# A change to a kernel

A Trainium2 kernel in Tile. Each change is traced through the code before it is run; then its result is given, and at the end why.

## The inputs

From the reference program:

~~~python
D_MODEL = 1024
BATCH = 1
SEQ = 512
DEPTH = 2
GRID_W = 64
PLE_DIM = 256
AB_WIDTH = D_MODEL // 2
NA_HEADS = 8
NA_HEAD_DIM = AB_WIDTH // NA_HEADS
NA_WIN_ROWS = 8
NA_WIN_COLS = 16
S5_GROUP = 16
S5_GROUPS = AB_WIDTH // S5_GROUP
S5_STATE = 64
RET_HEADS = 4
RET_QK_DIM = D_MODEL // RET_HEADS
RET_V_DIM = 2 * RET_QK_DIM
RET_CHUNK = 128
ROPE_BASE = 10000.0
D_FF = 2816
CONV_W = 3
N_EVEN = (DEPTH + 1) // 2
N_ODD = DEPTH // 2
EPS = 1e-6
kernel_name = 'hybrid_natten_s5_retnet_encoder'
F32 = jnp.float32
~~~

The reference program's inputs, by name, type and shape:

~~~text
x: float32 [1, 512, 1024]
p: float32 [2, 1, 512, 256]
ab_norm: float32 [1, 1024]
ab_w_in: float32 [1, 1024, 2048]
na_rpb: float32 [1, 8, 15, 31]
s5_lambda_re: float32 [1, 2, 32, 64]
s5_lambda_im: float32 [1, 2, 32, 64]
s5_log_dt: float32 [1, 2, 32]
s5_b_re: float32 [1, 2, 32, 64, 16]
s5_b_im: float32 [1, 2, 32, 64, 16]
s5_c_re: float32 [1, 2, 32, 16, 64]
s5_c_im: float32 [1, 2, 32, 16, 64]
s5_d: float32 [1, 512]
s5_w_glu: float32 [1, 512, 512]
s5_b_glu: float32 [1, 512]
ab_w_out: float32 [1, 1024, 1024]
ret_norm: float32 [1, 1024]
ret_w_in: float32 [1, 1024, 6144]
ret_decay: float32 [1, 2, 4]
ret_w_out: float32 [1, 2048, 1024]
ffn_norm: float32 [2, 1024]
ffn_w_up: float32 [2, 1024, 5632]
ffn_conv_w: float32 [2, 3, 5632]
ffn_conv_b: float32 [2, 5632]
ffn_w_down: float32 [2, 2816, 1024]
ple_norm: float32 [2, 1024]
ple_w_gate: float32 [2, 1024, 1024]
ple_w_proj: float32 [2, 256, 1024]
final_norm: float32 [1024]
~~~

## The kernel

This version passes the check below. Parts that the changes do not touch are left out, as marked.

~~~python
from contextlib import ExitStack
import concourse.bass as bass
import concourse.tile as tile
from concourse import mybir
from concourse._compat import with_exitstack
F32 = mybir.dt.float32
F32R = mybir.dt.float32r
ACTF = mybir.ActivationFunctionType
ALU = mybir.AluOpType
AX = mybir.AxisListType
D = 1024
S = 512
KD = D // 128
FF = 2816
KF = FF // 128
EPS = 1e-6
PI = 3.1415925
TWO_PI = 6.283185307179586
C1 = 6.28125
C2 = 0.0019350051879882812
C3 = TWO_PI - C1 - C2
MAGIC = 12582912.0
V_NORM = {"ab": 0, "ret": 8, "ffn0": 16, "ffn1": 24, "ple0": 32, "ple1": 40, "fin": 48}
V_BGLU = 56
V_DEC = 60
V_CW = 68
V_CB = V_CW + 264
V_LRE = V_CB + 88
V_LIM = V_LRE + 32
V_LDT = V_LIM + 32
NV = V_LDT + 32
NT = 53
RAW_BUFS = 3
SPLIT_BUFS = 4
DMA_AHEAD = 6
SPLIT_AHEAD = 3
GLU_AT = 10
FILL = (0,) + (1,) * 11
W2_K = (0, 0, 0, 1, 1, 2, 2, 2)
W2_A = (1, 1, 1, 1, 1, 1, 1, 1, 0, 0, 0, 0, 0)
CARRY_A = (0, 0, 0, 0, 0, 0, 0, 0, 1, 1, 1, 1, 1)
LOCAL_V = (1, 2, 2, 2)
CARRY_F = (1, 1, 0, 0, 0)
HELD = 5
LAG = 3
HOLD = 2
W1_AT = 4
SQ_LAG = 1
DO_X = (0, 0, 0, 6, 6, 6, 6, 6)
DO_W = 6
PLE_POOL = 3
NOLAG = 7
@with_exitstack
def trunk_kernel(ctx, tc, xn, xp, pT, wts, vec, s5bc, ddiag, bias, cs, dst, ident, out):
    nc = tc.nc
    pe, act, dve, pool = nc.tensor, nc.scalar, nc.vector, nc.gpsimd
    n_chunks = wts.shape[0]
    const = ctx.enter_context(tc.tile_pool(name="const", bufs=1))
    wraw = ctx.enter_context(tc.tile_pool(name="wraw", bufs=RAW_BUFS))
    wspl = ctx.enter_context(tc.tile_pool(name="wspl", bufs=SPLIT_BUFS))
    tp = ctx.enter_context(tc.tile_pool(name="act", bufs=NT))
    pp = ctx.enter_context(tc.tile_pool(name="ps", bufs=8, space=bass.MemoryType.PSUM))
    dp = ctx.enter_context(tc.tile_pool(name="scr", bufs=1, space=bass.MemoryType.DRAM))
    seq = [0]
    extra = [None]
    def T(dt=F32, shape=(128, 512), special=False):
        seq[0] += 1
        if special and extra[0] is not None:
            return extra[0].tile(list(shape), dt, name=f"e{seq[0]}", tag="e")
        return tp.tile(list(shape), dt, name=f"t{seq[0]}", tag="t")
    def PS():
        seq[0] += 1
        return pp.tile([128, 512], F32, name=f"ps{seq[0]}", tag="ps")
    def f(ap):
        return ap.bitcast(F32) if ap.dtype == F32R else ap
    raws, parts, late = {}, {}, []
    st = {"dma": 0, "split": 0, "pos": 0, "cur": -1}
    def w_dma(upto):
        while st["dma"] <= min(upto, n_chunks - 1):
            c = st["dma"]
            raws[c] = wraw.tile([128, 1024], F32, name=f"wr{c}", tag="wr")
            if c > 0:
                nc.sync.dma_start(out=raws[c], in_=wts[c])
            st["dma"] += 1
    def w_split(upto):
        if upto >= n_chunks:
            while late:
                late.pop(0)()
        while st["split"] <= min(upto, n_chunks - 1):
            w_split1(st["split"])
    def w_split1(c):
        w_dma(c)
        raw = raws.pop(c)
        h = wspl.tile([128, 1024], F32R, name=f"wh{c}", tag="wh")
        l = wspl.tile([128, 1024], F32R, name=f"wl{c}", tag="wl")
        act.activation(out=h, in_=raw, func=ACTF.Copy)
        if c < 4:
            dve.tensor_tensor(out=l, in0=raw, in1=f(h), op=ALU.subtract)
        else:
            late.append(lambda: dve.tensor_tensor(out=l, in0=raw, in1=f(h), op=ALU.subtract))
            if len(late) > 1:
                late.pop(0)()
        parts[c] = (h, l)
        st["split"] += 1
        w_dma(c + RAW_BUFS)
    def weights(n=1):
        c, o = divmod(st["pos"], 8)
        if c != st["cur"]:
            st["cur"] = c
            parts.pop(c - 1, None)
            w_split(c + SPLIT_AHEAD)
        st["pos"] += n
        h, l = parts[c]
        return h[:, 128 * o:128 * (o + n)], l[:, 128 * o:128 * (o + n)]
    def mm3(ps, lhs, rhs, start, stop):
        pe.matmul(out=ps, lhsT=lhs[1], rhs=rhs[0], start=start, stop=False)
        pe.matmul(out=ps, lhsT=lhs[0], rhs=rhs[0], start=False, stop=False)
        pe.matmul(out=ps, lhsT=lhs[0], rhs=rhs[1], start=False, stop=stop)
    def proj(xs):
        ps = PS()
        for k, x in enumerate(xs):
            mm3(ps, weights(), x, k == 0, k == len(xs) - 1)
        return ps
    def proj2(xs):
        pss = [PS(), PS()]
        ws = [[weights() for _ in range(KD)]]
        c = st["cur"]
        w_split(c + 1)
        h, l = parts[c + 1]
        ws.append([(h[:, 128 * k:128 * k + 128], l[:, 128 * k:128 * k + 128]) for k in range(KD)])
        order = [(i, k) for i in range(2) for k in range(KD - HOLD)]
        order += [(i, k) for k in range(KD - HOLD, KD) for i in range(2)]
        for i, k in order:
            mm3(pss[i], ws[i][k], xs[k], k == 0, k == KD - 1)
        weights(8)
        return pss
    def tt(eng, out, a, b, op):
        eng.tensor_tensor(out=out, in0=a, in1=b, op=op)
    def split(src, scale=None, low=None, special=False):
        h, l = T(F32R, special=special), T(F32R, special=special)
        low = low or dve
        if scale is None:
            act.activation(out=h, in_=src, func=ACTF.Copy)
            low.tensor_tensor(out=l, in0=src, in1=f(h), op=ALU.subtract)
        else:
            act.activation(out=h, in_=src, func=ACTF.Copy, scale=scale)
            dve.scalar_tensor_tensor(out=l, in0=src, scalar=scale, in1=f(h), op0=ALU.mult, op1=ALU.subtract)
        return h, l
    ones = const.tile([128, 128], F32, name="ones")
    mhalf = const.tile([128, 4], F32, name="mhalf")
    vecs = const.tile([128, NV], F32, name="vecs")
    idn = const.tile([128, 128], F32, name="idn")
    nvec = const.tile([128, KD], F32, name="nvec")
    def vcol(i):
        return vecs[:, i:i + 1]
    class SumSq:
        def __init__(self, eng=None):
            self.slow = self.quick = self.last = None
            self.eng = eng or pool
        def add(self, x, fast=False, last=False, sq=False):
            t = T()
            if fast or last:
# ... lines 163 to 165 left out
                elif self.quick is None:
                    self.quick = t
                else:
                    tt(dve, self.quick, self.quick, t, ALU.add)
            else:
                if sq:
                    act.activation(out=t, in_=x, func=ACTF.Square)
                else:
                    tt(pool, t, x, x, ALU.mult)
                if self.slow is None:
                    self.slow = t
                else:
                    tt(self.eng, self.slow, self.slow, t, ALU.add)
        def parts(self):
            p = [t for t in (self.slow, self.quick) if t is not None]
            if len(p) == 2:
                tt(dve, p[0], p[0], p[1], ALU.add)
            return p[:1] + ([self.last] if self.last is not None else [])
    nrm = ctx.enter_context(tc.tile_pool(name="nrm", bufs=2))
    def rsqrt(r, v, half):
        tt(pool, r, v, half, ALU.pow)
        tt(dve, v, v, r, ALU.mult)
        tt(dve, v, v, r, ALU.mult)
        dve.tensor_scalar(v, v, -0.5, 1.5, ALU.mult, ALU.add)
        tt(dve, r, r, v, ALU.mult)
    class Rstd:
        def __init__(self, ss, n):
            ps = PS()
            parts = ss.parts()
            for j in range(4):
                for i, t in enumerate(parts):
                    pe.matmul(out=ps[:, j:j + 1], lhsT=t[:, 128 * j:128 * j + 128], rhs=ones[:, 0:1],
                              start=i == 0, stop=i == len(parts) - 1)
            r = nrm.tile([128, 4], F32, name=f"r{seq[0]}", tag="r")
            v = nrm.tile([128, 4], F32, name=f"v{seq[0]}", tag="v")
            dve.tensor_scalar(v, ps[:, 0:4], 1.0 / n, EPS, ALU.mult, ALU.add)
            rsqrt(r, v, mhalf)
            self.col = r
        def spread(self):
            pr = PS()
            for j in range(4):
                pe.transpose(out=pr[:, 128 * j:128 * j + 128], in_=self.col[:, j:j + 1].to_broadcast([128, 128]),
                             identity=idn)
            self.row = T()
            act.activation(out=self.row, in_=pr, func=ACTF.Copy)
    def norm_in(x, key, k):
        return split(x, scale=vcol(V_NORM[key] + k))
    class Next:
        def __init__(self, key, fast=(KD - 2, KD - 1)):
            self.key, self.ss, self.xg, self.x, self.late = key, SumSq(), [], [], []
            self.fast = fast
        def push(self, x):
            k = len(self.x)
            self.x.append(x)
            if self.key == "fin":
                act.activation(out=self.full[:, k], in_=x, func=ACTF.Copy, scale=vcol(V_NORM["fin"] + k))
            else:
                h, l = T(F32R), T(F32R)
                g = vcol(V_NORM[self.key] + k)
                act.activation(out=h, in_=x, func=ACTF.Copy, scale=g)
                self.xg.append((h, l))
                self.late.append(lambda: dve.scalar_tensor_tensor(
                    out=l, in0=x, scalar=g, in1=f(h), op0=ALU.mult, op1=ALU.subtract))
                while len(self.late) > (1 if k < NOLAG else 0):
                    self.late.pop(0)()
            self.ss.add(x, fast=k in self.fast, last=k == KD - 1 and self.key == "fin")
    pj_scr = dp.tile([2, KD, 128, 512], F32, name="pj_scr")
    def mixer0():
        ph = ExitStack()
        sp = ph.enter_context(tc.tile_pool(name="m0", bufs=1))
        XV = sp.tile([128, 2, 64, 32], F32, name="XV")
        Tm = sp.tile([128, 32, 128], F32, name="Tm")
        U = sp.tile([128, 32, 64], F32, name="U")
        u_scr = dp.tile([4, 128, 8, 8, 8], F32, name="u_scr")
        k_scr = dp.tile([16, 32, 15, 16], F32, name="k_scr")
# ... lines 241 to 243 left out
        nc.sync.dma_start(out=nvec, in_=vec[:, 0:KD])
        nc.sync.dma_start(out=raws[0][:, 0:512], in_=wts[0][:, 0:512])
        nc.sync.dma_start(out=xt[1], in_=xp[1])
        nc.sync.dma_start(out=raws[0][:, 512:1024], in_=wts[0][:, 512:1024])
        svec = sp.tile([128, 96], F32, name="svec")
        nc.sync.dma_start(out=svec, in_=vec[:, V_LRE:V_LRE + 96])
# ... lines 250 to 263 left out
        dve.memset(ones, 1.0)
        act.activation(out=mhalf, in_=ones[:, 0:4], func=ACTF.Copy, scale=-0.5)
        bre, bim, cre, cim = braw
        sm = {}
        def small(name, n=32):
            sm[name] = sp.tile([128, n], F32, name="sm_" + name)
            return sm[name]
        def ts(o, a, s1, s2=None, op0=ALU.mult, op1=None):
            if s2 is None:
                dve.tensor_scalar(o, a, s1, None, op0)
            else:
                dve.tensor_scalar(o, a, s1, s2, op0, op1)
        pwr = sp.tile([128, 9, 32], F32, name="pwr")
        pwi = sp.tile([128, 9, 32], F32, name="pwi")
        p1r = sp.tile([128, 32, 8], F32, name="p1r")
        p1i = sp.tile([128, 32, 8], F32, name="p1i")
        p2r = sp.tile([128, 8, 32], F32, name="p2r")
        p2i = sp.tile([128, 8, 32], F32, name="p2i")
        MA = sp.tile([128, 2, 32], F32, name="MA")
        MB = sp.tile([128, 2, 32], F32, name="MB")
        ta, tb = small("ta", 128), small("tb", 128)
        todo = []
        def q(fn, *a, **kw):
            todo.append(lambda: fn(*a, **kw))
        def do(n):
            while todo and n > 0:
                todo.pop(0)()
                n -= 1
        def prep_small():
# ... lines 293 to 329 left out
            for have in (1, 2, 4):
# ... lines 331 to 341 left out
                q(tt, dve, pwi[:, 1 + have:1 + have + n, :], x, y, ALU.add)
            lo, hi = slice(0, 64), slice(64, 128)
            for src, a, b in ((pwr, p1r, p2r), (pwi, p1i, p2i)):
                av = a.rearrange("p g j -> p j g")
# ... lines 346 to 352 left out
        def v16(t):
            return t.rearrange("p (g h) -> p g h", h=16)
        def prep_b():
            fr = sm["fr"].rearrange("p (g o) -> p g o", o=1).to_broadcast([128, 32, 16])
            fi = sm["fi"].rearrange("p (g o) -> p g o", o=1).to_broadcast([128, 32, 16])
            for name, x, y, op in (("r", bre, bim, ALU.subtract), ("i", bim, bre, ALU.add)):
                bb[name] = T()
                t1 = T()
                tt(dve, v16(bb[name]), v16(x), fr, ALU.mult)
                tt(dve, v16(t1), v16(y), fi, ALU.mult)
                tt(dve, bb[name], bb[name], t1, op)
# ... lines 364 to 379 left out
        w1pre = {}
        def outer(eng, q, pr, pi, br, bi, op, order="j h"):
            gs = slice(4 * q, 4 * q + 4)
            hj = order == "h j"
            sh = [128, 4, 16, 8] if hj else [128, 4, 8, 16]
            def pw(t):
                if hj:
                    return t[:, gs, :].rearrange("p g (o j) -> p g o j", o=1).to_broadcast(sh)
                return t[:, :, gs].rearrange("p j (g o) -> p g j o", o=1).to_broadcast(sh)
            def bc(t):
                if hj:
                    return v16(t)[:, gs, :].rearrange("p g (h o) -> p g h o", o=1).to_broadcast(sh)
                return v16(t)[:, gs, :].rearrange("p g (o h) -> p g o h", o=1).to_broadcast(sh)
            a, b = T(), T()
            av, bv = (t.rearrange("p (g x y) -> p g x y", g=4, x=sh[2]) for t in (a, b))
            tt(eng, av, pw(pr), bc(br), ALU.mult)
            tt(eng, bv, pw(pi), bc(bi), ALU.mult)
            tt(eng, a, a, b, op)
            return a
        def prep_w1(q, c):
            eng = dve
            if c == "r":
                w1pre[c, q] = outer(eng, q, p1r, p1i, bb["r"], bb["i"], ALU.subtract, "h j")
            else:
                w1pre[c, q] = outer(eng, q, p1r, p1i, bb["i"], bb["r"], ALU.add, "h j")
        def trans_w1(q, c):
            src = w1pre.pop((c, q))
            ps = PS()
            for g in range(4):
                pe.transpose(out=ps[:, 128 * g:128 * g + 128], in_=src[:, 128 * g:128 * g + 128], identity=idn)
            w1t[c, q] = T()
            act.activation(out=w1t[c, q], in_=ps, func=ACTF.Copy)
        w2 = {}
        def prep_w2(q, c):
            eng = dve
            if c == "r":
                w2[c, q] = outer(eng, q, p2r, p2i, cre, cim, ALU.add)
            else:
                w2[c, q] = outer(eng, q, p2r, p2i, cim, cre, ALU.subtract)
        def strips(q):
            ps = PS()
            for n, c in enumerate(("r", "i")):
                for i in range(4):
                    g = 4 * q + i
                    pe.matmul(out=ps[32 * i:32 * i + 32, 0:128],
                              lhsT=bb[c, g // 16][:, g % 16].rearrange("p d h -> p (d h)"),
                              rhs=w2[c, q][:, 128 * i:128 * i + 128], start=n == 0, stop=n == 1)
            act.activation(out=Tm[:, q, :], in_=ps[:, 0:128], func=ACTF.Copy)
        def strips0():
            ps = PS()
            for b in range(4):
                bs = slice(128 * b, 128 * b + 128)
                pe.matmul(out=ps[:, bs], lhsT=bb["r"][:, bs], rhs=cre[:, bs], start=True, stop=False)
                pe.matmul(out=ps[:, bs], lhsT=bb["i"][:, bs], rhs=cim[:, bs], start=False, stop=True)
            t = T()
            tt(dve, t, ps, ddg, ALU.add)
            tv = t.rearrange("p (b g n) -> p b g n", b=4, n=16)
            kv = k_scr.rearrange("h (b g) l n -> h b g l n", g=8)
            for g in range(8):
                nc.sync.dma_start(out=kv[:, :, g, 7, :], in_=tv[16 * g:16 * g + 16, :, g, :])
        def toeplitz():
            kv = k_scr.rearrange("h (q i) l n -> i h q (l n)", i=4)
            for i in range(4):
                nc.sync.dma_start(out=kv[i, :, :, 128:240], in_=Tm[32 * i:32 * i + 16, 0:8, 0:112])
                nc.sync.dma_start(out=kv[i, :, :, 0:112], in_=Tm[32 * i + 16:32 * i + 32, 0:8, 16:128])
            ks = k_scr.rearrange("h g l n -> h g (l n)")
            for j in range(8):
                nc.sync.dma_start(out=Tm[j::8], in_=ks[:, :, 16 * (7 - j):16 * (7 - j) + 128])
        ss = SumSq(dve)
        xg = []
        raw = raws.pop(0)
        h = wspl.tile([128, 1024], F32R, name="wh0", tag="wh")
        l = wspl.tile([128, 1024], F32R, name="wl0", tag="wl")
# ... lines 453 to 457 left out
        for k in range(KD):
            xg.append(split(xt[k], scale=nvec[:, k:k + 1]))
            do(DO_X[k])
            if k < 2:
                p = slice(512 * k, 512 * k + 512)
                act.activation(out=h[:, p], in_=raw[:, p], func=ACTF.Copy)
                dve.tensor_tensor(out=l[:, p], in0=raw[:, p], in1=f(h[:, p]), op=ALU.subtract)
            if k == W1_AT:
                w_split(1)
            if k >= SQ_LAG:
                ss.add(xt[k - SQ_LAG], sq=True)
        for k in range(KD - SQ_LAG, KD):
            ss.add(xt[k], sq=True)
        up = []
        def u_out(m):
            t = T()
            tt(dve, t.rearrange("p (j r c) -> p j r c", j=8, r=8),
               up[m].rearrange("p (c j r) -> p j r c", c=8, j=8),
               rr.rearrange("p (c j r) -> p j r c", c=8, j=8), ALU.mult)
            nc.sync.dma_start(out=u_scr[m].rearrange("p j r c -> p (j r c)"), in_=t)
            nc.sync.dma_start(out=U[:, 8 * m:8 * m + 8, :], in_=u_scr[m].rearrange("(g h) j r c -> (h j) g (r c)", h=16))
# ... lines 479 to 495 left out
        def states(c, b):
            ps = PS()
            pw = ps.rearrange("p (c g) -> p g c", g=8)
            for i in range(8):
                g = 8 * b + i
                pe.matmul(out=pw[:, i, :],
                          lhsT=w1t["ri"[c], g // 4][:, 128 * (g % 4):128 * (g % 4) + 128],
                          rhs=U[:, g, :], start=True, stop=True)
            pv = ps.rearrange("p (c g) -> p c g", g=8)
            act.activation(out=XV[0:64, c, :, 8 * b:8 * b + 8], in_=pv[0:64], func=ACTF.Copy)
            act.activation(out=XV[64:128, c, ::-1, 8 * b:8 * b + 8], in_=pv[64:128], func=ACTF.Copy)
        def after_trans(q):
            trans_w1(q, "r")
            trans_w1(q, "i")
            if q % 2 == 1:
                states(0, q // 2)
                states(1, q // 2)
        w2_at, st_at = [0], [0]
        def next_w2(n):
            for _ in range(n):
                if w2_at[0] < 16:
                    prep_w2(w2_at[0] // 2, "ri"[w2_at[0] % 2])
                    w2_at[0] += 1
        def next_strips():
            if st_at[0] < 8 and ("i", st_at[0]) in w2:
                strips(st_at[0])
                st_at[0] += 1
                if st_at[0] == 8:
                    toeplitz()
        X5 = XV.rearrange("p c (s j) g -> p c s j g", j=8)
        work = {"local": [], "carry": []}
        chunk = {}
        def run(what, n):
            for _ in range(min(n, len(work[what]))):
                work[what].pop(0)()
        def prep_chunk():
            A, B = (t.rearrange("p (c j g) -> p c j g", c=2, j=8) for t in (T(), T()))
            dve.tensor_copy(A[:, 0, 0, :], pwr[:, 8, :])
            dve.tensor_copy(B[:, 1, 0, :], pwi[:, 8, :])
            for n in (1, 2, 4):
                ar, ai = A[:, 0, 0:n, :], B[:, 1, 0:n, :]
                mr = A[:, 0, n - 1:n, :].to_broadcast([128, n, 32])
                mi = B[:, 1, n - 1:n, :].to_broadcast([128, n, 32])
                x = ta[:, 0:32 * n].rearrange("p (a b) -> p a b", b=32)
                y = tb[:, 0:32 * n].rearrange("p (a b) -> p a b", b=32)
                tt(dve, x, ar, mr, ALU.mult)
                tt(dve, y, ai, mi, ALU.mult)
                tt(dve, A[:, 0, n:2 * n, :], x, y, ALU.subtract)
                tt(dve, x, ar, mi, ALU.mult)
                tt(dve, y, ai, mr, ALU.mult)
                tt(dve, B[:, 1, n:2 * n, :], x, y, ALU.add)
            act.activation(out=A[:, 1], in_=A[:, 0], func=ACTF.Copy)
            act.activation(out=B[:, 0], in_=B[:, 1], func=ACTF.Copy, scale=-1.0)
            chunk["A"], chunk["B"] = A, B
        def local(j):
            sh = [128, 2, 8, 32]
            a, b = (t.rearrange("p (c s g) -> p c s g", c=2, s=8) for t in (T(), T()))
            def m(t):
                return t.rearrange("p c (o g) -> p c o g", o=1).to_broadcast(sh)
            tt(dve, a, X5[:, :, :, j - 1, :], m(MA), ALU.mult)
            tt(dve, b, X5[:, ::-1, :, j - 1, :], m(MB), ALU.mult)
            tt(dve, a, a, X5[:, :, :, j, :], ALU.add)
            tt(dve, X5[:, :, :, j, :], a, b, ALU.add)
        def carry(s):
            sh = [128, 2, 8, 32]
            a, b = (t.rearrange("p (c j g) -> p c j g", c=2, j=8) for t in (T(), T()))
            tt(dve, a, X5[:, :, s - 1, 7:8, :].to_broadcast(sh), chunk["A"], ALU.mult)
            tt(dve, b, X5[:, ::-1, s - 1, 7:8, :].to_broadcast(sh), chunk["B"], ALU.mult)
            tt(dve, a, a, X5[:, :, s], ALU.add)
            tt(dve, X5[:, :, s], a, b, ALU.add)
        for k in range(1, 8):
            work["local"].append(lambda k=k: local(k))
            work["carry"].append(lambda k=k: carry(k))
        qt, kt = [], []
        for n in range(8):
            if n < 7:
                prep_w1(n + 1, "r")
                prep_w1(n + 1, "i")
            if n == 2:
                prep_blk()
            ps = proj(xg) if n else q0
            t = T()
            if n < 4:
                dve.scalar_tensor_tensor(out=t, in0=ps, scalar=0.125, in1=rr, op0=ALU.mult, op1=ALU.mult)
                qt.append(t)
            else:
                tt(dve, t, ps, rr, ALU.mult)
                kt.append(t)
            if n:
                after_trans(n - 1)
# ... lines 586 to 589 left out
        def fk_load(i):
            fk[i] = [T(), T()]
            for k in range(2):
                nc.sync.dma_start(out=fk[i][k], in_=pT[i, k])
        bts = {}
        def bias_load(h):
            if h < 8:
                bts[h] = T()
                nc.sync.dma_start(out=bts[h], in_=bias[h])
        pv = [PS() for _ in range(4)]
        for kp in range(4):
            for i in range(2):
                k = 2 * kp + i
                w = weights(4)
                for j in range(4):
                    js = slice(128 * j, 128 * j + 128)
                    mm3(pv[j], (xg[k][0][:, js], xg[k][1][:, js]), w, k == 0, k == KD - 1)
            if kp < 2:
                bias_load(kp)
            if kp == 1:
                fk_load(0)
            if kp == 3:
                fk[0] = [split(t) for t in fk[0]]
            run("local", LOCAL_V[kp])
        vt = []
        for j in range(4):
            t = T()
            act.activation(out=t, in_=pv[j], func=ACTF.Copy, scale=rc[:, j:j + 1])
            vt.append(t)
        del xg
        qe = []
        for i in range(4):
            t = sp.tile([128, 128], F32, name=f"qe{i}")
            act.activation(out=t[:, 0:64], in_=qt[i][:, 0:64], func=ACTF.Copy)
            act.activation(out=t[:, 64:128], in_=qt[i][:, 448:512], func=ACTF.Copy)
            qe.append(t)
        mx = sp.tile([128, 8, 4], F32, name="mx")
        sums = sp.tile([128, 8, 4], F32, name="sums")
        P2 = {}
        PTs = {}
        def scores(h):
            rows = slice(64 * (h % 2), 64 * (h % 2) + 64)
            q, k = qt[h // 2], kt[h // 2]
            bt = bts.pop(h)
            bias_load(h + 2)
            for half in range(2):
                ps = PS()
                for i in range(2):
                    b = 2 * half + i
                    if b < 3:
                        lhs, rhs = q[rows, 64 + 128 * b:192 + 128 * b], k[rows, 128 * b:128 * b + 256]
                    else:
                        lhs, rhs = qe[h // 2][rows], k[rows].rearrange("p (a t) -> p a t", t=128)[:, ::3, :]
                    pe.matmul(out=ps[:, 256 * i:256 * i + 256], lhsT=lhs, rhs=rhs, start=True, stop=True)
                P = T()
                for i in range(2):
                    b = 2 * half + i
                    v = 256 * (b == 3)
                    dve.tensor_tensor_reduce(out=P[:, 256 * i:256 * i + 256], in0=ps[:, 256 * i:256 * i + 256],
                                             in1=bt[:, v:v + 256], scale=-1.0, scalar=3e38, op0=ALU.add,
                                             op1=ALU.min, accum_out=mx[:, h, b:b + 1])
                    act.activation(out=P[:, 256 * i:256 * i + 256], in_=P[:, 256 * i:256 * i + 256], func=ACTF.Exp,
                                   scale=-1.0, bias=mx[:, h, b:b + 1], accum_out=sums[:, h, b:b + 1])
                P2[h, half] = P
        def scale(h):
            for half in range(2):
                P = P2[h, half]
                dve.reciprocal(out=sums[:, h, 2 * half:2 * half + 2], in_=sums[:, h, 2 * half:2 * half + 2])
                sc = sums[:, h, 2 * half:2 * half + 2].rearrange("p (a o) -> p a o", o=1).to_broadcast([128, 2, 256])
                Pv = P.rearrange("p (a k) -> p a k", a=2)
                tt(dve, Pv, Pv, sc, ALU.mult)
        def transp(h):
            for half in range(2):
                P = P2.pop((h, half))
                ps = PS()
                for i in range(4):
                    pe.transpose(out=ps[:, 128 * i:128 * i + 128], in_=P[:, 128 * i:128 * i + 128], identity=idn)
                t = T()
                act.activation(out=t, in_=ps, func=ACTF.Copy)
                PTs[h, half] = t
        def values(m):
            ps = PS()
            for half in range(2):
                for i in range(2):
                    b = 2 * half + i
                    for n in range(2):
                        for e in range(2):
                            h = 2 * m + e
                            ov = ps[64 * e:64 * e + 64, :].rearrange("p (r c) -> p c r", c=64)
                            if b < 3:
                                o, j = ov[:, 8 + 16 * b:24 + 16 * b, :], b + n
                            else:
                                o, j = ov.rearrange("p (a e) r -> p a e r", e=8)[:, ::7], 3 * n
                            pe.matmul(out=o, lhsT=vt[j][:, 64 * h:64 * h + 64],
                                      rhs=PTs[h, half][:, 256 * i + 128 * n:256 * i + 128 * n + 128],
                                      start=n == 0, stop=n == 1)
            for e in range(2):
                for half in range(2):
                    PTs.pop((2 * m + e, half))
            h_, l_ = T(F32R), T(F32R)
            act.activation(out=h_, in_=ps, func=ACTF.Copy)
            tt(dve, l_, ps, f(h_), ALU.subtract)
            mix.append((h_, l_))
        kept = []
        def keep():
            i, n, t = kept.pop(0)
            nc.sync.dma_start(out=pj_scr[i, n], in_=t)
        fills = [(i, n) for i in range(2) for n in range(KD)]
        def fill(count):
            for _ in range(min(count, len(fills))):
                i, n = fills.pop(0)
                if i == 0 and n == 4:
                    fk[1] = [split(t) for t in fk[1]]
                ps = proj(fk[i])
                t = T()
                act.activation(out=t, in_=ps, func=ACTF.Copy)
                kept.append((i, n, t))
                if len(kept) > 1:
                    keep()
        mix = []
        xr = []
        def x_load(n):
            for k in range(len(xr), len(xr) + n):
                x = T()
                nc.sync.dma_start(out=x, in_=xn[k])
                xr.append(x)
        for step in range(10 + LAG):
            if step < 8:
                scores(step)
            if LAG <= step < 8 + LAG:
                transp(step - LAG)
            next_w2(W2_A[step])
            if step == 2:
                fk_load(1)
            if step == 6:
                prep_chunk()
            if step < 8:
                scale(step)
            run("carry", CARRY_A[step])
            if step >= LAG + 2 and (step - LAG) % 2 == 0:
                values((step - LAG) // 2 - 1)
            next_strips()
            if step < len(FILL):
                fill(FILL[step])
            if step >= 9:
                x_load(2)
        fill(16)
        keep()
        fk.clear()
        while st_at[0] < 8:
            next_w2(2)
            next_strips()
        def first_half(n, between=None):
            ps = PS()
            for k in range(4):
                mm3(ps, weights(), mix[k], k == 0, k == 3)
                if between:
                    between(k)
            tt(dve, xr[n], ps, xr[n], ALU.add)
        sph = {}
        def phases(b):
            gs = slice(8 * b, 8 * b + 8)
            for c in range(2):
                t = T()
                v = t.rearrange("p (g c) -> p g c", c=64)
                eng = dve
                eng.memset(v[0:64, :, 0:1], 0.0)
                eng.memset(v[64:128, :, 63:64], 0.0)
                act.activation(out=v[0:64, :, 1:64], in_=XV[0:64, c, 0:63, gs].rearrange("p c g -> p g c"),
                               func=ACTF.Copy)
                act.activation(out=v[64:128, :, 0:63], in_=XV[64:128, c, 62::-1, gs].rearrange("p c g -> p g c"),
                               func=ACTF.Copy)
                sph[b, c] = v
        flat = XV.rearrange("p a b c -> p (a b c)")
        G = flat[:, 0:2048].rearrange("p (m j i n) -> p m j i n", m=2, j=8, n=16)
        YG = flat[:, 2048:4096].rearrange("p (f i c) -> p f i c", f=4, i=8)
        yps = {}
        def y_mm(m, i):
            if i % 4 == 0:
                yps["ps"] = PS()
            ps = yps["ps"]
            for n in range(3):
                for e in range(2):
                    b = 2 * m + e
                    g = 8 * b + i
                    ws = slice(128 * (g % 4), 128 * (g % 4) + 128)
                    pe.matmul(out=ps[64 * e:64 * e + 64, 128 * (i % 4):128 * (i % 4) + 128],
                              lhsT=U[:, g, :] if n == 0 else sph[b, n - 1][:, i, :],
                              rhs=Tm[:, g, :] if n == 0 else w2["ri"[n - 1], g // 4][:, ws],
                              start=n == 0, stop=n == 2)
            if i % 4 == 3:
                act.activation(out=G[:, m, :, i - 3:i + 1, :].rearrange("p j i n -> p i j n"),
                               in_=ps.rearrange("p (i j n) -> p i j n", i=4, n=16), func=ACTF.Gelu)
        def y_out(m):
            for jh in range(2):
                ps = PS()
                for j in range(4):
                    pe.transpose(out=ps[:, 128 * j:128 * j + 128],
                                 in_=G[:, m, 4 * jh + j].rearrange("p i n -> p (i n)"), identity=idn)
                for e in range(2):
                    src = ps.rearrange("p (j e c) -> p j e c", j=4, e=2)[:, :, e, :]
                    if e == 0:
                        act.activation(out=YG[:, 2 * m + e, 4 * jh:4 * jh + 4, :], in_=src, func=ACTF.Copy)
                    else:
                        dve.tensor_copy(YG[:, 2 * m + e, 4 * jh:4 * jh + 4, :], src)
        for n in range(HELD):
            run("carry", CARRY_F[n])
            first_half(n)
        for b in range(4):
            phases(b)
        first_half(HELD)
        for m in range(2):
            for i in range(8):
                y_mm(m, i)
        y_out(0)
        first_half(HELD + 1)
        y_out(1)
        ygs = [split(YG[:, b].rearrange("p i c -> p (i c)")) for b in range(4)]
        first_half(7)
        mix5 = []
        for n in range(4):
            ps = proj(ygs)
            t = T()
            act.activation(out=t, in_=ps, func=ACTF.Sigmoid, bias=vcol(V_BGLU + n))
            tt(dve, t, t, YG[:, n].rearrange("p i c -> p (i c)"), ALU.mult)
            h_, l_ = T(F32R), T(F32R)
            tv = t.rearrange("p (i c) -> p i c", i=8)
            hv = h_.rearrange("p (c i) -> p i c", i=8)
            act.activation(out=hv, in_=tv, func=ACTF.Copy)
            tt(dve, l_.rearrange("p (c i) -> p i c", i=8), tv, f(hv), ALU.subtract)
            mix5.append((h_, l_))
        ph.close()
        nx = Next("ffn0", fast=(1, 3, 5, 6, 7))
        for n in range(KD):
            ps = proj(mix5)
            x = T()
            tt(dve, x, ps, xr[n], ALU.add)
            nx.push(x)
        return nx
    def ffn(i, cur, key):
        ph = ExitStack()
        sp = ph.enter_context(tc.tile_pool(name=f"ff{i}", bufs=1))
        extra[0] = ph.enter_context(tc.tile_pool(name=f"fe{i}", bufs=20))
        pads = [sp.tile([128, 514], F32, name=f"pad{j}") for j in range(4)]
        for t in pads:
            pool.memset(t[:, 0:514:513], 0.0)
        hid = []
        st_ = None
        for m in range(KF):
            cc = []
            if m == 0:
# ... lines 841 to 843 left out
                st_.spread()
            else:
                pss = pre or [proj(cur.xg)]
                pss.append(proj(cur.xg))
                pre = None
            for half in range(2):
                ps = pss[half]
                t = pads[(2 * m + half) % 4]
                j = 22 * half + m
                tt(dve, t[:, 1:513], ps, st_.row, ALU.mult)
                c = T()
                cw = V_CW + 132 * i
                act.activation(out=c, in_=t[:, 1:513], func=ACTF.Identity, scale=vcol(cw + 44 + j),
                               bias=vcol(V_CB + 44 * i + j))
                dve.scalar_tensor_tensor(out=c, in0=t[:, 0:512], scalar=vcol(cw + j), in1=c, op0=ALU.mult, op1=ALU.add)
# ... lines 859 to 861 left out
            act.activation(out=cc[1], in_=cc[1], func=ACTF.Gelu)
            tt(pool, cc[0], cc[0], cc[1], ALU.mult)
            use = m < 10
            h, l = T(F32R, special=use), T(F32R, special=use)
            act.activation(out=h, in_=cc[0], func=ACTF.Copy)
            tt(pool, l, cc[0], f(h), ALU.subtract)
            hid.append((h, l))
        cur.xg = None
# ... lines 870 to 879 left out
    def ple(i, cur, key):
        ph = ExitStack()
        nx = Next(key)
        if key == "fin":
            nx.full = ph.enter_context(tc.tile_pool(name="fin", bufs=1)).tile([128, KD, 512], F32, name="full")
        prj = []
        def load():
            t = T()
            nc.sync.dma_start(out=t, in_=pj_scr[i, len(prj)])
            prj.append(t)
        sig = {}
        def gated(n, psg):
            t = T()
            tt(dve, t, psg, st_.row, ALU.mult)
            act.activation(out=t, in_=t, func=ACTF.Sigmoid)
            sig[n] = t
        def finish(n):
            t = sig.pop(n)
            tt(pool if n < PLE_POOL else dve, t, t, prj[n], ALU.mult)
            x = T()
            tt(dve, x, t, cur.x[n], ALU.add)
            nx.push(x)
        load()
        load()
        gs = proj2(cur.xg)
        st_ = Rstd(cur.ss, D)
        load()
        gs.append(proj(cur.xg))
        st_.spread()
        for n in range(3):
            gated(n, gs[n])
        finish(0)
        finish(1)
        for n in range(3, KD):
# ... lines 914 to 918 left out
            finish(n - 1)
        else:
            finish(KD - 1)
        ph.close()
        return nx
    def last_out(cur, prj, row, nx, before):
        ws = [weights() for _ in range(KD)]
        g = vcol(V_NORM["fin"] + KD - 1)
        cut = [slice(0, 256), slice(256, 512)]
        pss = [PS(), PS()]
        def gate(hh):
            for k in range(KD):
                mm3(pss[hh][:, 0:256], ws[k], (cur.xg[k][0][:, cut[hh]], cur.xg[k][1][:, cut[hh]]), k == 0, k == KD - 1)
        xl, sq = nx.full[:, KD - 1], T()
        va = nrm.tile([128, 4], F32, name="va", tag="r")
# ... lines 934 to 936 left out
        parts = nx.ss.parts()
        psa = PS()
        for j in range(4):
            for i, t in enumerate(parts):
                pe.matmul(out=psa[:, j:j + 1], lhsT=t[:, 128 * j:128 * j + 128], rhs=ones[:, 0:1],
                          start=i == 0, stop=i == len(parts) - 1)
        dve.tensor_scalar(va, psa[:, 0:4], 1.0 / D, EPS, ALU.mult, ALU.add)
        turned, rs = {}, {}
        def turn(ks, js):
            for j in js:
                for k in ks:
                    if (j, k // 4) not in turned:
                        turned[j, k // 4] = PS()
                    pe.transpose(out=turned[j, k // 4][:, 128 * (k % 4):128 * (k % 4) + 128],
                                 in_=nx.full[:, k, 128 * j:128 * j + 128], identity=idn)
        def value(hh):
            cs = cut[hh]
            t = T()[:, 0:256]
            x = xl[:, cs]
            tt(dve, t, pss[hh][:, 0:256], row[:, cs], ALU.mult)
            act.activation(out=t, in_=t, func=ACTF.Sigmoid)
            tt(dve, t, t, prj[:, cs], ALU.mult)
            tt(dve, x, t, cur.x[KD - 1][:, cs], ALU.add)
            act.activation(out=sq[:, cs], in_=x, func=ACTF.Square)
            act.activation(out=x, in_=x, func=ACTF.Copy, scale=g)
        def factor(hh):
            ps = PS()
            for j in range(2):
                js = slice(256 * hh + 128 * j, 256 * hh + 128 * j + 128)
                pe.matmul(out=ps[:, j:j + 1], lhsT=sq[:, js], rhs=ones[:, 0:1], start=True, stop=True)
            v = nrm.tile([128, 2], F32, name=f"vl{hh}", tag="vl")
            r = nrm.tile([128, 2], F32, name=f"rl{hh}", tag="rl")
            dve.scalar_tensor_tensor(out=v, in0=ps[:, 0:2], scalar=1.0 / D, in1=va[:, 2 * hh:2 * hh + 2],
                                     op0=ALU.mult, op1=ALU.add)
            rsqrt(r, v, mhalf[:, 0:2])
            rs[hh] = r
        def write(hh):
            for i in range(2):
                j = 2 * hh + i
                for p in range(2):
                    o = T()
                    if p == 0:
                        act.activation(out=o, in_=turned[j, p], func=ACTF.Copy, scale=rs[hh][:, i:i + 1])
                    else:
                        dve.tensor_scalar(o, turned[j, p], rs[hh][:, i:i + 1], None, ALU.mult)
                    nc.sync.dma_start(out=out[128 * j:128 * j + 128, 512 * p:512 * p + 512], in_=o)
# ... lines 983 to 988 left out
    def retention(cur, key):
        ph = ExitStack()
        sp = ph.enter_context(tc.tile_pool(name="rt", bufs=1))
        sp2 = ph.enter_context(tc.tile_pool(name="rt2", bufs=2))
        extra[0] = ph.enter_context(tc.tile_pool(name="rte", bufs=16))
        dpos = sp.tile([128, 896], F32, name="dpos")
        dneg = sp.tile([128, 896], F32, name="dneg")
        nc.sync.dma_start(out=dpos, in_=dst[0])
        nc.sync.dma_start(out=dneg, in_=dst[1])
        cosr, sinr = T(special=True), T(special=True)
        nc.sync.dma_start(out=cosr, in_=cs[0])
        nc.sync.dma_start(out=sinr, in_=cs[1])
        lg = sp.tile([128, 8], F32, name="lg")
# ... lines 1002 to 1007 left out
        def gated(h, sg, ss):
            hs = []
            def one():
                hs.append(Rstd(ss, 512))
            def two():
                hs[0].spread()
                for e in range(4):
                    tt(dve, sg[e], sg[e], hs[0].row, ALU.mult)
                    ys[4 * h + e] = split(sg[e], low=pool, special=4 * h + e < 7)
            return one, two
        for h in range(4):
            strip = sp2.tile([128, 896], F32, name=f"strip{h}", tag="strip")
            act.activation(out=strip, in_=dpos, func=ACTF.Copy, scale=lg[:, h:h + 1])
            dve.scalar_tensor_tensor(out=strip, in0=dneg, scalar=lg[:, 4 + h:5 + h], in1=strip, op0=ALU.mult, op1=ALU.add)
            act.activation(out=strip, in_=strip, func=ACTF.Exp)
            qk = []
            for w in range(2):
                if st_ is None:
# ... lines 1026 to 1030 left out
                    tt(dve, sinr, sinr, st_.row, ALU.mult)
                else:
                    ps = pre or [proj(xg)]
                    ps.append(proj(xg))
# ... lines 1035 to 1037 left out
                for (c0, c1, op) in ((cosr, sinr, ALU.subtract), (sinr, cosr, ALU.add)):
                    a, b = T(), T()
                    tt(dve, a, ps[0], c0, ALU.mult)
                    tt(dve, b, ps[1], c1, ALU.mult)
                    tt(pool, a, a, b, op)
                    qk.append(split(a, low=pool))
            pv = [PS() for _ in range(4)]
            for k in range(KD):
                w = weights(4)
# ... lines 1047 to 1101 left out
def _arrays(np, a):
    f4 = np.float32
    def nat(w):
        k, n = w.shape
        t = w.reshape(k // 128, 128, n // 128, 128).transpose(2, 0, 1, 3)
        return t.reshape(-1, 128, 128)
    def wide(w):
        k, n = w.shape
        t = w.reshape(k // 128, 128, n // 128, 128).transpose(0, 2, 1, 3)
        return t.reshape(-1, 128, 128)
# ... lines 1112 to 1115 left out
    def ffn(i):
        up = nat(a["ffn_w_up"][i]).reshape(2, 22, 8, 128, 128).transpose(1, 0, 2, 3, 4).reshape(-1, 128, 128)
        return [up, nat(a["ffn_w_down"][i])]
    def ple(i):
        return [nat(a["ple_w_gate"][i])]
# ... lines 1121 to 1126 left out
    wts = np.ascontiguousarray(flat.reshape(-1, 8, 128, 128).transpose(0, 2, 1, 3).reshape(-1, 128, 1024))
# ... lines 1128 to 1131 left out
    def cols(v):
        return v.reshape(-1, 128).T
    def rep(v):
        return np.broadcast_to(v.reshape(1, -1), (128, v.size))
    def states(v):
        return v.transpose(0, 2, 1).reshape(128, 32)
# ... lines 1138 to 1156 left out
    for var, (qc, kc) in enumerate(((np.arange(8, 24), np.arange(32)),
                                    (np.r_[0:8, 56:64], np.r_[0:16, 48:64]))):
        q_c, q_r = np.repeat(qc, 8), np.tile(np.arange(8), 16)
        k_c, k_r = np.repeat(kc, 8), np.tile(np.arange(8), 32)
# ... lines 1161 to 1172 left out
def kernel(**inputs):
# ... lines 1174 to 1180 left out
    for name, v in arrays.items():
        feed[f"in_{name}_dram"] = v
        args.append(nc.dram_tensor(f"in_{name}_dram", v.shape, F32, kind="ExternalInput").ap())
    args.append(nc.dram_tensor("out_0_dram", (S, D), F32, kind="ExternalOutput").ap())
# ... lines 1185 to 1190 left out
~~~

## The check

Each version is built for the chip and then run in the instruction-level simulator with its race detector on. The run must end, and the outputs must be finite and agree with the reference within bounds. A version can fail by a data race, a semaphore race, a deadlock, NaN or inf, wrong values, a read of memory that it has not written, or a refusal by the build. The simulator fills memory that was never written with NaN and refuses most reads of bytes that still belong to an earlier tile. Tile gives a tile its slot at its first write; tiles of one tag take their slots in the order in which the code first writes them, while other ready work may be reordered; a deadlock over slots is found when the kernel is built. The race detector takes semaphore waits and drains, with what follows from them, as order. Queue order serves between TensorE's matmuls and transposes, except in the row-tile case below; on another engine it does not order a compute instruction's write after an earlier compute instruction's read, whatever the distance. It also counts as data races, when nothing orders them, two engines on one PSUM bank and 32-partition quadrant, reads included; two matmuls from different row tiles of one tiling mode into one bank and quadrant; and two Pool instructions in which different Q7 cores both read or both write the same 16 partitions, the cores being counted from each operand's start partition. A wait on an engine's compute instruction covers its earlier compute instructions. Most reads of SBUF or PSUM bytes last written under another tensor's name are refused, padding included.

## Change 1, to the kernel above

~~~diff
--- before.py
+++ after.py
@@ -38,9 +38,8 @@
 FILL = (0,) + (1,) * 11
 W2_K = (0, 0, 0, 1, 1, 2, 2, 2)
 W2_A = (1, 1, 1, 1, 1, 1, 1, 1, 0, 0, 0, 0, 0)
-CARRY_A = (0, 0, 0, 0, 0, 0, 0, 0, 1, 1, 1, 1, 1)
+CARRY_A = (0, 0, 0, 0, 0, 0, 0, 1, 1, 1, 2, 2, 0)
 LOCAL_V = (1, 2, 2, 2)
-CARRY_F = (1, 1, 0, 0, 0)
 HELD = 5
 LAG = 3
 HOLD = 2
@@ -50,6 +49,7 @@
 DO_W = 6
 PLE_POOL = 3
 NOLAG = 7
+WL_DMA = (8, 16)
 @with_exitstack
 def trunk_kernel(ctx, tc, xn, xp, pT, wts, vec, s5bc, ddiag, bias, cs, dst, ident, out):
     nc = tc.nc
@@ -94,7 +94,12 @@
         h = wspl.tile([128, 1024], F32R, name=f"wh{c}", tag="wh")
         l = wspl.tile([128, 1024], F32R, name=f"wl{c}", tag="wl")
         act.activation(out=h, in_=raw, func=ACTF.Copy)
-        if c < 4:
+        if WL_DMA[0] <= c < WL_DMA[1]:
+            while late:
+                late.pop(0)()
+            act.activation(out=l, in_=raw, func=ACTF.Copy, scale=-1.0)
+            pool.dma_start(out=l, in_=wts[c], accum_op=ALU.add)
+        elif c < 4:
             dve.tensor_tensor(out=l, in0=raw, in1=f(h), op=ALU.subtract)
         else:
             late.append(lambda: dve.tensor_tensor(out=l, in0=raw, in1=f(h), op=ALU.subtract))
@@ -627,20 +632,27 @@
         sums = sp.tile([128, 8, 4], F32, name="sums")
         P2 = {}
         PTs = {}
-        def scores(h):
-            rows = slice(64 * (h % 2), 64 * (h % 2) + 64)
-            q, k = qt[h // 2], kt[h // 2]
+        sps = {}
+        def scores(m):
+            for half in range(2):
+                for e in range(2):
+                    sps[2 * m + e, half] = PS()
+                for i in range(2):
+                    b = 2 * half + i
+                    for e in range(2):
+                        rows = slice(64 * e, 64 * e + 64)
+                        q, k = qt[m], kt[m]
+                        if b < 3:
+                            lhs, rhs = q[rows, 64 + 128 * b:192 + 128 * b], k[rows, 128 * b:128 * b + 256]
+                        else:
+                            lhs, rhs = qe[m][rows], k[rows].rearrange("p (a t) -> p a t", t=128)[:, ::3, :]
+                        pe.matmul(out=sps[2 * m + e, half][:, 256 * i:256 * i + 256], lhsT=lhs, rhs=rhs,
+                                  start=True, stop=True)
+        def soft(h):
             bt = bts.pop(h)
             bias_load(h + 2)
             for half in range(2):
-                ps = PS()
-                for i in range(2):
-                    b = 2 * half + i
-                    if b < 3:
-                        lhs, rhs = q[rows, 64 + 128 * b:192 + 128 * b], k[rows, 128 * b:128 * b + 256]
-                    else:
-                        lhs, rhs = qe[h // 2][rows], k[rows].rearrange("p (a t) -> p a t", t=128)[:, ::3, :]
-                    pe.matmul(out=ps[:, 256 * i:256 * i + 256], lhsT=lhs, rhs=rhs, start=True, stop=True)
+                ps = sps.pop((h, half))
                 P = T()
                 for i in range(2):
                     b = 2 * half + i
@@ -715,13 +727,15 @@
                 xr.append(x)
         for step in range(10 + LAG):
             if step < 8:
-                scores(step)
+                if step % 2 == 0:
+                    scores(step // 2)
+                soft(step)
             if LAG <= step < 8 + LAG:
                 transp(step - LAG)
             next_w2(W2_A[step])
             if step == 2:
                 fk_load(1)
-            if step == 6:
+            if step == 5:
                 prep_chunk()
             if step < 8:
                 scale(step)
@@ -733,6 +747,22 @@
                 fill(FILL[step])
             if step >= 9:
                 x_load(2)
+        sph = {}
+        def phases(b):
+            gs = slice(8 * b, 8 * b + 8)
+            for c in range(2):
+                t = T()
+                v = t.rearrange("p (g c) -> p g c", c=64)
+                eng = dve
+                eng.memset(v[0:64, :, 0:1], 0.0)
+                eng.memset(v[64:128, :, 63:64], 0.0)
+                act.activation(out=v[0:64, :, 1:64], in_=XV[0:64, c, 0:63, gs].rearrange("p c g -> p g c"),
+                               func=ACTF.Copy)
+                dve.tensor_copy(v[64:128, :, 0:63], XV[64:128, c, 62::-1, gs].rearrange("p c g -> p g c"))
+                sph[b, c] = v
+        for b in range(4):
+            phases(b)
+            fill(1)
         fill(16)
         keep()
         fk.clear()
@@ -746,20 +776,6 @@
                 if between:
                     between(k)
             tt(dve, xr[n], ps, xr[n], ALU.add)
-        sph = {}
-        def phases(b):
-            gs = slice(8 * b, 8 * b + 8)
-            for c in range(2):
-                t = T()
-                v = t.rearrange("p (g c) -> p g c", c=64)
-                eng = dve
-                eng.memset(v[0:64, :, 0:1], 0.0)
-                eng.memset(v[64:128, :, 63:64], 0.0)
-                act.activation(out=v[0:64, :, 1:64], in_=XV[0:64, c, 0:63, gs].rearrange("p c g -> p g c"),
-                               func=ACTF.Copy)
-                act.activation(out=v[64:128, :, 0:63], in_=XV[64:128, c, 62::-1, gs].rearrange("p c g -> p g c"),
-                               func=ACTF.Copy)
-                sph[b, c] = v
         flat = XV.rearrange("p a b c -> p (a b c)")
         G = flat[:, 0:2048].rearrange("p (m j i n) -> p m j i n", m=2, j=8, n=16)
         YG = flat[:, 2048:4096].rearrange("p (f i c) -> p f i c", f=4, i=8)
@@ -793,10 +809,7 @@
                     else:
                         dve.tensor_copy(YG[:, 2 * m + e, 4 * jh:4 * jh + 4, :], src)
         for n in range(HELD):
-            run("carry", CARRY_F[n])
             first_half(n)
-        for b in range(4):
-            phases(b)
         first_half(HELD)
         for m in range(2):
             for i in range(8):
~~~

### Trace

1. Hunks in order.
- Constants: `CARRY_A` becomes (0×7, 1, 1, 1, 2, 2, 0), `CARRY_F` goes, `WL_DMA = (8, 16)` is new.
- `w_split1`: for chunks 8..15 the tile `l` (tag "wl", F32R, [128,1024]) is written by an ACT Copy with `scale=-1.0`, then by a Pool DMA from `wts[c]` (F32, DRAM) with `accum_op=ALU.add`.
- `scores` is split: `scores(m)` fills four PSUM tiles (tag "ps", 8 slots) for heads 2m and 2m+1; `soft(h)` reads them.
- Step loop: `scores` on even steps, `soft` on steps 0..7, `prep_chunk` at step 5.
- `phases` moves ahead of `fill(16)`, with `fill(1)` between calls; one of its copies moves from ACT to DVE. Eight tiles of tag "t".
- The old `phases` and `run("carry", CARRY_F[n])` are removed.

2. Values of the new low half. The old line gives `l = round(raw − h)` with `h = round(raw)`. The new ACT line writes `round(−raw)` into an F32R tile, which is `−h` for a sign-symmetric rounding. The DMA then adds `wts[c]`, the same bytes as `raw`, so `l = raw − h`. The values agree provided the accumulate adds in fp32.

3. Legality of that DMA. The Trainium skill's page "DMA: Bandwidth & Descriptors" puts both accumulate and cast on the GpSimd queue only, and says a float32r destination always casts. `pool.dma_start` is on that queue, so the engine is right. This one DMA both casts F32 to F32R and accumulates. Whether the two may be combined in one DMA, the Trainium skill does not say. A further question is whether a matmul operand of dtype F32R may be last written by an accumulating DMA; in the kernel above every F32R tile is last written by ACT, DVE or Pool compute. This stays open as a possible refusal by the build; no printed line decides it.

4. Order on `l`. ACT writes, the DMA reads and writes the same tile, the matmuls in `mm3` read it as `lhs[1]` or, where `weights(4)` is passed as `rhs`, as `rhs[1]`. All three name the tile `wl{c}`, so Tile places waits between them. The same page warns that an accumulating DMA loses a concurrent write; the only other writer is the ACT Copy, which precedes it through that wait. All 128×1024 elements are written by ACT before the accumulate reads them.

5. The `late` queue. At c=8 `late` holds the closure for chunk 7; `while late` issues it before `wl8` is written, so "wl" tiles are first written in chunk order. For c=8..15 nothing is queued. At c=16 one closure is appended and stays; c=17 pops it. Chunk 17 is split when `weights` enters chunk 14, ahead of the use of chunk 16. Slot use: entering chunk c splits c+3, which needs the slot of c−1, whose matmuls are all issued earlier. `raw` is now released after two ACT reads. The Pool DMA depends only on ACT, so it adds no cycle.

6. Carry count. The new `CARRY_A` sums to 1+1+1+2+2 = 7, equal to the seven queued `carry(k)`. The old total was 5 + 2 = 7. First `carry(1)` runs at step 7; `prep_chunk` set `chunk["A"]`, `chunk["B"]` at step 5. `LOCAL_V` sums to 7, finished before the loop. The last `carry(7)` runs at step 11, so `phases(0)` after the loop reads final `XV`. `prep_chunk` uses `ta`, `tb`, `pwr`, `pwi`, all written long before step 5.

7. `scores(m)` and row tiles. `e=0` uses partitions 0..63, `e=1` uses 64..127: two row tiles. Each goes to its own tile `sps[2m+e, half]`, hence its own bank. Within one tile both matmuls (i=0,1) come from the same row tile, at columns 0:256 and 256:512, each `start=True, stop=True`; the Trainium skill's page "PSUM — Partial Sum Buffer" says such a start clears bits only, so the first result survives. Slot reuse by another row tile passes through the DVE readers of the earlier tile, a semaphore order. Indices: m=0 gives `qt[0]`, heads 0,1; m=3 gives `qt[3]`, heads 6,7, matching the old `h // 2`, `h % 2`. `soft(h)` pops (h,0), (h,1); all 16 keys are made and popped.

8. PSUM slots. First writes in an even step, say step 4: S(4,0), S(5,0), S(4,1), S(5,1). Head 5's two tiles stay until `soft(5)` in step 5. Between: `transp(1)` takes 2, `next_strips` at most 1, `fill` 1; `values` runs on odd steps only (step ≥5, step−3 even). Held at most 4 + 4 = 8, and S(4,*) are freed by DVE `soft(4)`, which needs only earlier work. Step 5: `soft(5)` is issued first and takes no PSUM, so head 5's banks are released before `transp(2)` and `values(0)` need them. Step 0 and step 6 follow the same count. No cycle on "ps".

9. Tag "t", 53 slots, at the new place of `phases`. Counted as tiles whose last reader is later in the code, after the loop: `w2` only reaches `sum(W2_A) = 8` here plus up to `sum(W2_K) = 8` from lines left out, 16 in all, held to `y_mm`; `xr` 8 (steps 9..12, 2 each); `mix` 4 pairs = 8; `fk[1]` split 4; `kept` 2; `sph` 8. That gives 46. Fills: `FILL` sums to 11 in the loop, four `fill(1)` reach 15, `fill(16)` does the last. The `braw` tiles behind `cre` and `cim`, and `bb` and `rr`, are defined in lines left out; their last printed readers (`prep_w2`, `strips`, the q/k loop) lie earlier once all 16 `w2` and 8 strips are done. Then `fk` and `kept` free, leaving 40, the same set the old code held at `phases`. 46 is below 53.

10. Inside the loop, step 5..7: `prep_chunk` A, B live one step earlier, while `qt`, `kt`, `qe` sources are alive. `scores(3)` now ends at step 6, freeing `qt[m]`, `kt[m]` a step sooner than before. `carry` takes two short-lived tiles at step 7. At step 5: `w2` about 14, `qt`/`kt` 2 needed later, `vt` 4, `bts` 2, `P2` 6–8, `PTs` 4, `fk` 4–6, `kept` 2, A/B 2, `mix` 2: about 46 plus `braw` and `bb` tiles from lines left out. This is close to 53; against the old step 6 the printed difference is small, with `qt`/`kt` freed earlier. The exact total cannot be formed.

11. The new DVE copy. `v[64:128, :, 0:63]` from `XV[64:128, c, 62::-1, gs]`: shape [64,8,63] on both sides, fp32 SBUF to SBUF, distinct tensors, start partition 64. Its neighbours are DVE memsets on column 63 and column 0 of other partitions, disjoint bytes. All of `v` is written: rows 0:64 columns 0 and 1:64, rows 64:128 columns 63 and 0:63. `G` later overwrites `XV` under the same tile, after these reads by Tile's waits.

12. Weight order. `fill` calls still precede `first_half(0)`; the sequence of `weights()` calls is unchanged.

13. Weighing. No printed line yields a certain fault. The riskiest new access is the accumulating, casting `pool.dma_start(out=l, ...)`: its order and initial bytes are closed by the ACT Copy into the same tile just above it, its legality is open. A refusal at build ranks first among possible faults, a slot deadlock on "t" second. The forecast is a pass, with modest confidence.

Verdict before the run: it passes the check (chance of passing: 52 in 100).

### Result

The version passed the check.

## Why change 1 passed

A near version read memory that it had not written, or went out of bounds:

~~~text
RuntimeError: Attempt to read data for sbuf tensor wl7_439 (id: 105) accessed memory that's potentially conflicting with
  - wl8_517 (line 95, id: 122)
~~~

From that version to this one:

~~~diff
--- before.py
+++ after.py
@@ -96,4 +96,6 @@
         act.activation(out=h, in_=raw, func=ACTF.Copy)
         if WL_DMA[0] <= c < WL_DMA[1]:
+            while late:
+                late.pop(0)()
             act.activation(out=l, in_=raw, func=ACTF.Copy, scale=-1.0)
             pool.dma_start(out=l, in_=wts[c], accum_op=ALU.add)
~~~

The easiest break is the order of first writes on tag "wl". For `c` from 4 to 7 the passing version defers the write of `l` through `late`, so `wl7` is still unwritten when chunk 8 is split. The new branch writes `wl8` at once by the ACT Copy with `scale=-1.0`. The lines `while late: late.pop(0)()` issue the subtract into `wl7` first, so chunk order holds.

The near version lacks the flush. By the code, chunks 8..15 neither append nor pop, so the closure for chunk 7 waits until c=16 appends a second one. Chunk 16 is split on entering chunk 13, while the matmuls on chunk 7 read `lhs[1]` earlier. A tile gets its slot at its first write and most reads of another tile's bytes are refused; these are the check's rules. The message names this pair: a read of `wl7_439` meets `wl8_517`. Likely `wl8` took the slot that `wl7` had not yet claimed.

In the kernel before the change, `if len(late) > 1: late.pop(0)()` at c=8 did this job.

The casting, accumulating DMA sits on the GpSimd queue, as the Trainium skill's page "DMA: Bandwidth & Descriptors" requires. Cast and accumulate combined on a chip: not run.

The trace in hindsight. Step 5 decided it: it found chunk 7's closure in `late` at c=8 and named `while late` as the closing line. Step 13 ranked the DMA's legality and tag "t" above it.

Step 10 miscounts in "`fk` 4–6" at step 5. `fk[0]` keeps its four split tiles until the fill of step 8, `fk[1]` holds two loaded tiles, and the fill of step 5 is the fifth, at which `if i == 0 and n == 4` splits them into four; so `fk` holds 6 before that fill and 8 after it. `PTs` also reaches 6 between `transp(2)` and `values(0)`, not 4.

Steps 9 and 10 rested on left-out lines (the use of `W2_K`, the tiles of `braw` and `bb`). The pass settles both open doubts for the check: the build accepts the DMA, and no slot deadlock occurs on "t" or "ps".

To carry over. When a new branch writes a tile at once where the old path deferred that write through a queue such as `late`, check who now pops the last queued closure, and that it is issued before the next tile of the tag is written and before its own first read.
